# A change to a kernel

A Trainium2 kernel in raw Bass. Each change is traced through the code before it is run; then its result is given, and at the end why.

## The inputs

From the reference program:

~~~python
D_MODEL = 1024
BATCH = 1
SEQ = 512
DEPTH = 1
GRID_W = 64
CTX_LEN = 256
H_RET = 4
RET_DK = 128
RET_DV = 128
RET_W = H_RET * RET_DV
H_GDN = 4
GDN_DK = 128
GDN_DV = 128
GDN_W = H_GDN * GDN_DV
SHORT_CONV = 3
CHUNK = 128
ROPE_BASE = 10000.0
N_STATE = 2 * RET_W + 2 * GDN_W + 4 * H_GDN
N_QUERY = 2 * RET_W + 2 * GDN_W + 2 * D_MODEL
N_IN = N_STATE + N_QUERY
N_EXPERTS = 64
TOP_K = 8
N_GROUPS = 8
TOPK_GROUPS = 4
D_EXPERT = 256
D_SHARED = 256
ROUTED_SCALE = 2.5
EXPERT_BLOCK = 128
EPS = 1e-6
D_MIX = D_MODEL
CONV_CH = D_MIX // 2
CONV_WIDTH = 31
N_HEADS = 8
HEAD_DIM = (D_MIX - CONV_CH) // N_HEADS
ATTN_W = N_HEADS * HEAD_DIM
NA_ROWS = 8
NA_COLS = 16
QB_W = 16
KB_W = 32
N_EXPERTS_2 = 16
D_EXPERT_2 = 2048
EC_FACTOR = 2
N_MOD = 6
NEG_INF = -1e30
W_IN_COLS = 2 * CONV_CH + 3 * ATTN_W
_drawn_inputs = setup_inputs
def setup_inputs(seed=0):
    out = dict(first_inputs(seed))
    for name, value in second_inputs(seed + 1).items():
        if name != "x":
            out[name + "_2"] = value
    return out
def setup_inputs(seed=0):
    import zlib
    import numpy as np
    out = dict(_drawn_inputs(seed))
    spreads = {}
    factors = {'norm_mix_post': 3.65,
     'norm_ffn_post': 5.486,
     'ret_gn_w': 4.362,
     'gdn_norm_w': 4.1,
     'ctx_2': 3.268,
     'b_mod_2': 4.5,
     'norm_mix_g_2': 8.0,
     'conv_b_2': 8.0,
     'conv_ln_g_2': 8.0,
     'conv_ln_b_2': 8.0,
     'rpb_2': 8.0,
     'norm_ffn_g_2': 8.0}
    for name, (base, spread) in spreads.items():
        noise = np.random.default_rng([zlib.crc32(name.encode()), seed]).standard_normal(out[name].shape)
        drawn = base * np.exp(spread * noise) if base else spread * noise
        out[name] = jnp.asarray(drawn.astype(out[name].dtype))
    for name, factor in factors.items():
        out[name] = (out[name] * factor).astype(out[name].dtype)
    return out
~~~

## The kernel

This version passes the check below. Parts that the changes do not touch are left out, as marked.

~~~python
from contextlib import ExitStack
import concourse.bass as bass
import numpy as np
from concourse import mybir
ALU = mybir.AluOpType
ACT = mybir.ActivationFunctionType
F32 = mybir.dt.float32
I32 = mybir.dt.int32
U32 = mybir.dt.uint32
AX = mybir.AxisListType.X
EPS = 1e-6
NX, NC = 4, 2
# ... lines 13 to 54 left out
    cols, at = {}, 0
# ... lines 56 to 63 left out
        self.sem, self.unit, self.n, self.table, self.total = sem, unit, 0, {}, None
    def up(self, *step):
        self.n += self.unit
        assert self.total is None or self.n <= self.table[step], (step, self.n)
        if self.total is None:
            self.table[step] = self.n
        return self.sem, self.unit
    def at(self, *step):
        return self.sem, self.table[step] if self.total is not None else 0
# ... lines 73 to 93 left out
        self.arena, self.at, self.hi = arena, lo, hi
# ... lines 95 to 107 left out
class Kernel:
    W = 53100
    def __init__(self, nc, ctx, I, out):
        self.nc, self.I, self.out = nc, I, out
        self.S = Signals(nc, ctx)
        self.arena = ctx.enter_context(nc.sbuf_tensor("arena", [128, self.W], F32))
        self.ps = [ctx.enter_context(nc.psum_tensor(f"b{i}", [128, 512], F32)) for i in range(8)]
        cst = Area(self.arena, 0, self.W)
        self.CT = cst(NCONST)
        self.C = {k: self.CT[:, a:a + n] for k, (a, n) in CCOLS.items()}
# ... lines 118 to 125 left out
        self.base1 = cst.at
# ... lines 127 to 129 left out
        self.eps = self.tiny(1)
# ... lines 131 to 135 left out
        self.h2d2 = self.h2d.rearrange("t (h d) -> (t h) d", h=2)
        self.ovd = dram("ovd", [65, 1], I32)
        self.slotd = dram("slotd", [128, 130], I32)
    def area(self, lo, hi=None):
        return Area(self.arena, lo, hi or self.W)
    def tiny(self, n):
        self.small_at += n
        assert self.small_at <= 1024
        return self.small[:, self.small_at - n:self.small_at]
class Norm:
    def __init__(self, K, name, tiles, bufs, trash, ssc, dstT, banks, shared=True):
        self.shared = shared
        self.K, self.name, self.tiles, self.bufs, self.trash = K, name, tiles, bufs, trash
        self.ssc, self.dstT, self.banks = ssc, dstT, banks
        S = K.S
        self.mm, self.dve, self.act, self.pool = S("norm_mm"), S("norm_dve"), S("norm_act"), S("norm_pool")
# ... lines 152 to 158 left out
        e.activation(r, r, ACT.Sqrt, bias=self.K.eps, scale=1.0 / 1024).then_inc(*self.act.up(n, "rms", i))
    def scale(self, e, i):
# ... lines 161 to 223 left out
class Rows:
    def __init__(self, K, name, rows, gains, banks):
        self.K, self.name, self.rows, self.gains, self.banks = K, name, rows, gains, banks
        S = K.S
        self.mm, self.dve, self.act = S("rows_mm"), S("rows_dve"), S("rows_act")
    def spread(self, e, n):
        N = len(self.banks)
        _, j, sel, _, _ = self.rows[n]
        for h in range(2):
            i = 2 * n + h
            if i >= N:
                b = (i - N) // 2
                e.wait_ge(*(self.act if self.rows[b][3] is None else self.dve).at(self.name, b, (i - N) % 2))
            g, b = (2 * j + h) % 4, (2 * j + h) // 4
            r = slice(32 * g, 32 * g + 2)
            e.matmul(self.K.ps[self.banks[i % N]][:, :], self.K.C[sel][r, :], self.K.msb[r, b, :],
                     start=True, stop=True).then_inc(*self.mm.up(self.name, n, h))
# ... lines 241 to 247 left out
    def take_dve(self, e, n):
        dst, _, _, gain, plus = self.rows[n]
        if gain is not None:
            for h in range(2):
                cs = slice(h * 512, (h + 1) * 512)
# ... lines 253 to 261 left out
def first_rows(K):
    S, C, I, ps, msb = K.S, K.C, K.I, K.ps, K.msb
# ... lines 264 to 266 left out
    gains = ar(1024).rearrange("p (n d) -> p n d", n=1)
    ring = [ar(6144) for _ in range(3)]
    ss = K.tiny(6)
    piece = lambda k: ring[k // 3][:, (k % 3) * 2048:(k % 3 + 1) * 2048]
    came_w = [S.dma(f"modw{k}") for k in range(8)]
    came_c, came_c2, came_b, came_const = S.dma("cvec"), S.dma("cvec2"), S.dma("modb"), S.dma("consts")
    came_gain, came_x, came_cx = S.dma("gains"), S.dma("x"), S.dma("cx")
    mm, dve, act_ = S("first_mm"), S("first_dve"), S("first_act")
    rows = Rows(K, "first", [(S1c, 0, "selc", None, 0.0), (A1c, 1, "selc", 0, 1.0),
                             (S1x, 0, "selx", None, 0.0), (A1x, 1, "selx", 0, 1.0)], gains, range(3, 8))
# ... lines 277 to 279 left out
    K.norm1, K.first_mm = norm, mm
# ... lines 281 to 338 left out
def projections(K):
    S, C, I, ps, HT = K.S, K.C, K.I, K.ps, K.HT
    ar = K.area(K.keep1)
    K.FM = FM = ar(12 * 772).rearrange("p (b n) -> p b n", b=12)
    K.RK = RK = ar(3072).rearrange("p (t n) -> p t n", t=6)
    K.RV = RV = ar(3072).rearrange("p (t n) -> p t n", t=6)
    K.RQ = RQ = ar(2048).rearrange("p (t n) -> p t n", t=4)
    GABf = ar(96)
    K.GAB = GABf.rearrange("p (t n) -> p t n", t=6)
    K.keep2 = ar.at
# ... lines 349 to 355 left out
    K.lg, K.alog, K.dtb = lgs[:, 0:8], lgs[:, 8:16], lgs[:, 16:24]
    came_w = [S.dma("win0"), S.dma("win1")]
    came_ab, came_cw, came_lg = S.dma("wab"), S.dma("convw"), S.dma("decays")
    mm, dve, act_, pool_ = S("proj_mm"), S("proj_dve"), S("proj_act"), S("proj_pool")
    K.proj_act, K.proj_dve, K.proj_pool, K.came_lg = act_, dve, pool_, came_lg
    SC = 128.0 ** -0.5
    groups = []
    for ci, (kind, b0) in enumerate((("g", 0), ("v", 4), ("q", 8)), 1):
# ... lines 364 to 370 left out
    for ci, (kind, M, tiles) in enumerate((("rk", RK, 6), ("rv", RV, 6)), 4):
# ... lines 372 to 387 left out
        for i, (kind, ci, dst, where, _) in enumerate(groups):
# ... lines 389 to 412 left out
        kind, where = groups[i][0], groups[i][3]
        return 96 if kind == "ab" else where[2] if kind in ("abT", "g", "v", "q") else 512
    def take_act(e, i):
        e.wait_ge(*mm.at(i))
        e.activation(groups[i][2], ps[i % 8][:, 0:width(i)], ACT.Copy,
                     scale=SC if groups[i][0] == "rk" else 1.0).then_inc(*act_.up("out", i))
# ... lines 419 to 461 left out
    K.wrq, K.came_wrq = wr[0], came_w[0]
    K.rope_k = Rope(K, "k", RK)
    K.rope_q = Rope(K, "q", RQ)
# ... lines 465 to 467 left out
        C, S = K.C, K.S
# ... lines 469 to 489 left out
        S, I = K.S, K.I
        self.K, self.mring = K, mring
# ... lines 492 to 494 left out
        self.pieces = [(j, hf, k) for j in range(5) for hf in range(2) for k in range(8)]
        self.came = [S.dma("modp0"), S.dma("modp1")]
        self.came_b, self.out = S.dma("modbias"), S.dma("modout")
        self.mm, self.dve = S("modrow_mm"), S("modrow_dve")
# ... lines 499 to 537 left out
def by_heads(K):
    S, FM, ps = K.S, K.FM, K.ps
    ar = K.area(K.keep2)
    ar(128), ar(36)
    K.KT = KT = ar(3072).rearrange("p (h n) -> p h n", h=4)
    K.QT = QT = ar(2048).rearrange("p (h n) -> p h n", h=4)
    K.KM = KM = ar(3072).rearrange("p (t n) -> p t n", t=6)
    K.VM = VM = ar(3072).rearrange("p (t n) -> p t n", t=6)
    K.keep3 = ar.at
# ... lines 547 to 549 left out
    SC = 128.0 ** -0.5
    mm, dve, act_, pool_ = S("heads_mm"), S("heads_dve"), S("heads_act"), S("heads_pool")
    K.heads_mm, K.heads_dve, K.heads_act, K.heads_pool = mm, dve, act_, pool_
# ... lines 553 to 564 left out
        for i, (kind, t) in enumerate(groups):
# ... lines 566 to 587 left out
        kind, t = groups[i]
        if kind == "rq":
            return K.RQ[:, t, :], ps[i % 7][:, :]
        if kind in dst:
# ... lines 592 to 650 left out
    S, C, ps = K.S, K.C, K.ps
# ... lines 652 to 662 left out
    K.keep4 = ar.at
    ra = K.area(K.R0, K.R0 + 4096)
    K.RO = RO = ra(2048).rearrange("p (t n) -> p t n", t=4)
    K.GO = ra(2048).rearrange("p (t n) -> p t n", t=4)
# ... lines 667 to 669 left out
    K.LA = LA = K.tiny(48).rearrange("p (t n) -> p t n", t=6)
    K.BE = BE = K.tiny(48).rearrange("p (t n) -> p t n", t=6)
# ... lines 672 to 674 left out
    mm, dve, act_, pool_ = S("ret_mm"), S("ret_dve"), S("ret_act"), S("ret_pool")
    K.ret = (mm, dve, act_, pool_)
    orders = ((4, 5, 0, 1, 2, 3), (5, 4, 3, 2, 1, 0))
# ... lines 678 to 680 left out
    bank = {g: ps[i % 7] for i, g in enumerate(groups)}
# ... lines 682 to 735 left out
        e.activation(CD, lg, ACT.Exp, scale=128.0).then_inc(*act_.up("cd"))
# ... lines 737 to 745 left out
        e.activation(w1, w1, ACT.Exp, scale=-1.0).then_inc(*act_.up("exp"))
# ... lines 747 to 755 left out
        e.tensor_tensor(DT, DT, per_col(C["up"], 4), ALU.mult).then_inc(*dve.up("dt", 0))
# ... lines 757 to 825 left out
def delta_rule(K):
    S, C, ps = K.S, K.C, K.ps
# ... lines 828 to 838 left out
    rows = ModRows(K, mring, gw(512))
    mm, dve, act_, pool_ = S("gdn_mm"), S("gdn_dve"), S("gdn_act"), S("gdn_pool")
    K.gdn = (mm, dve, act_, pool_)
    K.modrows = rows
# ... lines 843 to 877 left out
    bank = {x: ps[i % 7] for i, x in enumerate(order)}
    before = {x: order[i - 7] for i, x in enumerate(order) if i >= 7}
# ... lines 880 to 913 left out
        kind, lv = u
# ... lines 915 to 1012 left out
    def act_large(e, n, ph):
        s, d, t = units[n]
        B = sets[n % 3]
        if ph == 0:
# ... lines 1017 to 1023 left out
            e.activation(B["ET"], B["ET"], ACT.Exp).then_inc(*act_.up(n, "ET"))
            e.wait_ge(*dve.at(n, "rest"))
            e.activation(B["neg"][:, 0:4], B["neg"][:, 0:4], ACT.Exp).then_inc(*act_.up(n, "tail"))
        elif ph == 2:
# ... lines 1028 to 1034 left out
            e.activation(h64(B["off"][half(d), :]), p[half(d), :, half(1 - d)], ACT.Copy).then_inc(*act_.up(n, "T"))
# ... lines 1036 to 1125 left out
                    e.tensor_copy(S_[d], p[:, :]).then_inc(*dve.up(n, "S"))
# ... lines 1127 to 1130 left out
                    e.tensor_tensor(S_[d], S_[d], p[:, :], ALU.add).then_inc(*dve.up(n, "S"))
# ... lines 1132 to 1167 left out
    def sp(e):
        all_of(e, *K.ret)
        for tick in range(ticks):
            if tick < len(rows.pieces):
                rows.sp(e, tick)
    return pe, dve_, act, pool, sp
def mixer_out(K):
    S, C, I, ps, HT, X = K.S, K.C, K.I, K.ps, K.HT, K.X
    RO, GO = K.RO, K.GO
    ar = K.area(K.keep1)
# ... lines 1178 to 1181 left out
    GT = ar(8192).rearrange("p (t n) -> p t n", t=4)
# ... lines 1183 to 1185 left out
    A1c, S1c = GT[:, 2, 1024:2048], GT[:, 3, 1024:2048]
    GZf, RGf = GZ.rearrange("p t n -> p (t n)"), RG.rearrange("p t n -> p (t n)")
    RYf, GYf = RYT.rearrange("p h n -> p (h n)"), GYT.rearrange("p h n -> p (h n)")
    K.KFc = KFc = RYf[:, 0:1024].rearrange("p (b n) -> p b n", b=4)
    K.VTc = VTc = RYf[:, 1024:2048].rearrange("p (t n) -> p t n", t=2)
    K.A1x, K.S1x = GYf[:, 0:1024], GYf[:, 1024:2048]
    cbufs = [GT[:, i, 1024:2048] for i in range(2)]
    K.ss2 = ss2 = K.tiny(20)
    K.H2T = K.area(K.base1)(4096).rearrange("p (k n) -> p k n", k=8)
    r1, r2, r3 = K.tiny(16), K.tiny(16), K.tiny(16)
    K.ssm = ssm = K.tiny(12)
# ... lines 1197 to 1200 left out
    MT = K.area(K.keep1)(4096).rearrange("p (k n) -> p k n", k=8)
    HTc = K.area(K.base1 + 4096)(2048).rearrange("p (k n) -> p k n", k=8)
    came_gnw, came_x, came_gain, came_rows = S.dma("gnw"), S.dma("xagain"), S.dma("gainsout"), S.dma("rows2")
    came_w = [S.dma(f"wout{i}") for i in range(3)]
    mm, dve, act_, pool_ = S("out_mm"), S("out_dve"), S("out_act"), S("out_pool")
# ... lines 1206 to 1212 stand in the diff
                               (K.A1x, 1, "selx", 0, 1.0)], gw2.rearrange("p (n d) -> p n d", n=1), range(4, 8))
    norm_c = Norm(K, "mix2c", [(cx[:, i, :], A1c, S1c, i * 128) for i in range(2)], cbufs, RGf[:, 0:1024],
# ... lines 1215 to 1218 left out
    K.norm2, K.rows_first2 = norm, rows2
    came_cx, came_gain2, K.came_h2 = S.dma("cx2"), S.dma("gains2"), S.dma("h2rows")
# ... lines 1221 to 1224 left out
    groups += [("mt", t, h) for t in range(4) for h in range(2)]
    bank = {g: ps[i % 8] for i, g in enumerate(groups)}
# ... lines 1227 to 1235 left out
    def sp(e):
# ... lines 1237 to 1239 left out
        for n in range(10):
            if n == 9:
                e.wait_ge(*mm.at("go", 3, 1))
# ... lines 1243 to 1255 stand in the diff
        rows.done(e)
        all_of(e, K.modrows.out)
        e.dma_start(K.msb, K.modd).then_inc(*came_rows.up())
        for t in range(4):
            if t == 3:
                e.wait_ge(*mm.at("wo", 3, 0))
# ... lines 1262 to 1264 left out
    def pe(e):
        all_of(e, *K.gdn[1:])
        all_of(e, K.modrows.dve)
        for i, g in enumerate(groups):
# ... lines 1269 to 1296 left out
            else:
                _, t, half = g
                e.wait_ge(*dve.at("merged", t, 1))
                for q in range(4):
                    x = e.transpose(p[:, hs(q)], GT[:, t, hs(half * 4 + q)], K.ident)
# ... lines 1302 to 1311 stand in the diff
        wo(e, 1)
        e.wait_ge(*act_.at("wo", 0, 1))
# ... lines 1314 to 1316 left out
        wo(e, 2)
        e.wait_ge(*act_.at("wo", 1, 1))
# ... lines 1319 to 1321 left out
        wo(e, 3)
# ... lines 1323 to 1326 left out
        e.wait_ge(*act_.at("wo", 3, 1))
        e.wait_ge(*act_.at("k", 1))
        rows2.spread(e, 2)
        rows2.spread(e, 3)
        e.wait_ge(*rows2.dve.at("block2", 3, 1))
        norm.transpose(e, 2)
# ... lines 1333 to 1340 stand in the diff
                x = e.matmul(ps[2 * t + c][:, :], MT[:, k, hs(t)], w[:, k, :], start=(k == 0), stop=(k == 7))
            x.then_inc(*mm.up("wo", t, c))
    def context(e, kind, i):
# ... lines 1344 to 1346 left out
        if (kind, i) == ("k", 0):
            e.wait_ge(*act_.at("wo", 2, 1))
# ... lines 1349 to 1361 left out
    def act(e):
        all_of(e, *K.gdn)
        for n in range(6):
            for t in range(4):
                e.wait_ge(*mm.at("gate", n, t))
                dst = (RG, GZ)[n][:, t, :] if n < 2 else GT[:, t, (n - 2) * 512:(n - 1) * 512]
                e.activation(dst, bank["gate", n, t][:, :], ACT.Silu if n < 2 else ACT.Sigmoid).then_inc(*act_.up("gate", n, t))
            if n == 1:
                e.wait_ge(*dve.at("sums"))
                e.activation(r2, r2, ACT.Sqrt, bias=K.eps, scale=1.0 / 128).then_inc(*act_.up("sqrt", 2))
                e.activation(r3, r3, ACT.Sqrt, bias=K.eps, scale=1.0 / 128).then_inc(*act_.up("sqrt", 3))
        for kind, dst in (("ryt", RYT), ("gyt", GYT)):
# ... lines 1374 to 1376 left out
        for t in range(4):
            e.wait_ge(*mm.at("mt", t, 0))
            e.activation(MT[:, 0:4, hs(t)], heads(bank["mt", t, 0][:, :]), ACT.Copy).then_inc(*act_.up("mt", t, 0))
# ... lines 1380 to 1384 left out
        for t in range(4):
            O = GT[:, t, 0:1024]
            for c in range(2):
                e.wait_ge(*mm.at("wo", t, c))
                e.activation(O[:, c * 512:(c + 1) * 512], ps[2 * t + c][:, :], ACT.Copy).then_inc(*act_.up("wo", t, c))
# ... lines 1390 to 1393 left out
            e.activation(ssm[:, t:t + 1], ssm[:, t:t + 1], ACT.Sqrt, bias=K.eps, scale=1.0 / 1024).then_inc(*act_.up("rms", t))
# ... lines 1395 to 1422 left out
    def dve_(e):
# ... lines 1424 to 1434 left out
        e.tensor_reduce(r3, q2, AX, ALU.add).then_inc(*dve.up("sums"))
# ... lines 1436 to 1446 left out
        for kind, dst in (("ryt", RYT), ("gyt", GYT)):
# ... lines 1448 to 1451 left out
        for t in range(4):
            for c in range(2):
                for kind, at in (("ro", 0), ("go", 1024)):
                    cs = slice(at + c * 512, at + (c + 1) * 512)
                    e.wait_ge(*mm.at(kind, t, c))
                    e.tensor_tensor(GT[:, t, cs], GT[:, t, cs], bank[kind, t, c][:, :], ALU.mult).then_inc(*dve.up(kind, t, c))
                cs = slice(c * 512, (c + 1) * 512)
# ... lines 1459 to 1461 left out
        for t in range(4):
            e.wait_ge(*mm.at("mt", t, 1))
            e.tensor_copy(MT[:, 4:8, hs(t)], heads(bank["mt", t, 1][:, :])).then_inc(*dve.up("mt", t, 1))
        e.wait_ge(*came_gain.at("out"))
# ... lines 1466 to 1509 left out
def off(ap):
    return bass.IndirectOffsetOnAxis(ap=ap, axis=0)
RANKS2 = 32
BLOCKS = 64 + RANKS2
MID = 48
MORE = 56
def experts(K):
    S, C, I, ps = K.S, K.C, K.I, K.ps
# ... lines 1518 to 1526 left out
    K.after_ring = ar.at
# ... lines 1528 to 1794 left out
    def top8(e):
# ... lines 1796 to 1810 left out
        e.tensor_tensor(o5, gj, gi, ALU.is_equal).then_inc(*dve.up("equal"))
# ... lines 1812 to 1829 left out
        for t in range(4):
            e.max_index(IX.bitcast(U32)[:, t * 8:t * 8 + 8], V8[:, t * 8:t * 8 + 8], CA[:, t, :]).then_inc(*dve.up("topi", t))
        e.wait_ge(*dve.now())
        e.tensor_copy(IXf, IX.bitcast(U32)).then_inc(*dve.up("topf"))
        e.wait_ge(*dve.now())
        e.tensor_tensor(o3(OH), per_col(C["iota64"], 32), per_row(IXf, 32, 64), ALU.is_equal).then_inc(*dve.up("onehot"))
# ... lines 1836 to 1850 left out
    def place(e):
        e.wait_ge(*mm.at("counts"))
# ... lines 1853 to 1864 left out
        e.tensor_scalar(H[0:64, :], C["iota64"][0:64, :], rcol, None, ALU.is_equal).then_inc(*dve.up("H"))
# ... lines 1866 to 1910 left out
        e.tensor_tensor(PSW, per_col(C["iota64"], 32), per_row(Pf, 32, 64), ALU.is_equal).then_inc(*dve.up("PS"))
# ... lines 1912 to 1914 left out
        for n in range(32):
            if n >= 12:
                e.wait_ge(*mm.at("table", n - 12))
            e.tensor_scalar(BS[n % 12], C["iota"], Bf[:, n:n + 1], None, ALU.is_equal).then_inc(*dve.up("BS", n))
        e.wait_ge(*mm.at("table", 31))
        e.tensor_copy(TB, ps[6][:, 0:160]).then_inc(*dve.up("TB"))
        e.wait_ge(*mm.at("table2"))
        e.tensor_scalar(E0, ps[7][:, 0:160], 0.0, 8192.0, ALU.is_equal, ALU.mult).then_inc(*dve.up("E0"))
        e.wait_ge(*dve.now())
        e.scalar_tensor_tensor(out=GI.bitcast(I32), in0=ps[7][:, 0:160], scalar=C["below"], in1=E0, op0=ALU.add, op1=ALU.add).then_inc(*dve.up("slots"))
    def dve_(e):
# ... lines 1926 to 1932 left out
        for i in range(N):
            if i == MID:
                ov_dve(e)
            e.wait_ge(*act_.at("silu", i))
            e.tensor_tensor(HD[i % 2], HD[i % 2], ps[i % 2][:, 128:256], ALU.mult).then_inc(*dve.up("hid", i))
            if i + 1 < N:
                tokens_dve(e, i + 1)
    def tokens_dve(e, i):
        e.wait_ge(*mm.at("xt", i))
        if i >= 2:
            e.wait_ge(*mm.at("gu", i - 2))
# ... lines 1944 to 1946 left out
    def gather(e, i):
        if i < N:
# ... lines 1949 to 1951 left out
            e.indirect_dma_start(XG[i % 6], None, K.h2d2, off(GI.bitcast(U32)[:, b:b + 1]), bounds_check=1023,
                                 oob_is_err=False).then_inc(*came_xg[i % 6].up(i))
    def pool(e):
# ... lines 1955 to 1964 left out
        for i in range(6):
# ... lines 1966 to 1972 stand in the diff
            if i >= 3:
                e.wait_ge(*yout[(i - 3) % 4].at(i - 3))
# ... lines 1975 to 1980 stand in the diff
    gcol, wcol = K.tiny(1), K.tiny(1)
    XG += [later(512), later(512)]
    xr, yb, hd, hdt = later(512), later(512), later(128), later(128)
    xtr = later(512).rearrange("p (c n) -> p c n", c=4)
    b_gu, b_dn, b_t, b_ht = ps[MID % 2], ps[(MID + 1) % 2], ps[6 + (MID + 1) % 2], ps[2 + MID % 2]
    def more(e):
        all_of(e, came_ov)
        return e.value_load(K.ovd[0:1, 0:1], min_val=1, max_val=MORE)
    counts = {}
    def ov_sp(e, k):
        freed(e, k, "gu")
        freed(e, k, "dn")
        if isinstance(e, Count):
            return
        counts["sp"] = n = more(e)
        e.dma_start(K.ovd[64:65, :], K.ovd[0:1, :]).then_inc(o["free"], 16)
        with e.Fori(0, n) as i:
# ... lines 1998 to 2001 left out
    def ov_end(e):
        if isinstance(e, Count):
            return
        e.wait_ge(o["free"], counts["sp"] * 16 + 16)
        e.dma_start(K.ovd[64:65, :], K.ovd[0:1, :]).then_inc(o["end"], 16)
    def ov_slots(e, gi, ws):
        e.dma_start(gcol.bitcast(I32), K.slotd[:, gi], allow_slow_non_contiguous=True).then_inc(o["idx"], 16)
        e.dma_start(wcol.bitcast(I32), K.slotd[:, ws], allow_slow_non_contiguous=True).then_inc(o["idx"], 16)
    def ov_first(e):
        if isinstance(e, Count):
# ... lines 2012 to 2025 stand in the diff
            e.wait_ge(*yout[last % 4].at(last))
            e.indirect_dma_start(K.yd[0], off(gcol.bitcast(U32)), yb, None, bounds_check=1023, oob_is_err=False,
                                 compute_op=ALU.add).then_inc(o["yw"], 16)
# ... lines 2029 to 2034 stand in the diff
        with e.Fori(0, more(e)) as i:
            e.wait_ge(o["xg"], i * 16 + 16)
            for c in range(4):
                x = e.transpose(b_t[:, hs(c)], xr[:, hs(c)], K.ident)
# ... lines 2039 to 2045 left out
            x.then_inc(o["gu"], 1)
# ... lines 2047 to 2054 left out
    def ov_dve(e):
        if isinstance(e, Count):
            return
        with e.Fori(0, more(e)) as i:
# ... lines 2059 to 2066 left out
    def ov_act(e):
        if isinstance(e, Count):
            return
        with e.Fori(0, more(e)) as i:
            e.wait_ge(o["gu"], i + 1)
# ... lines 2072 to 2074 left out
def combine(K):
    S, ps, X = K.S, K.ps, K.X
    at = K.area(K.keep1 + 8192)
    late = K.area(K.keep1 + 28672)
# ... lines 2079 to 2096 left out
    def act(e):
        begin(e)
        for t in range(4):
# ... lines 2100 to 2104 left out
            e.activation(r, r, ACT.Sqrt, bias=K.eps, scale=1.0 / 1024).then_inc(*act_.up("rms", t))
# ... lines 2106 to 2146 left out
def projections2(K):
# ... lines 2148 to 2173 left out
    def sp(e):
        for ci in range(5):
# ... lines 2176 to 2181 left out
            if ci == 2:
                e.dma_start(cw, I["convw_2"]).then_inc(*came_cw.up())
                e.dma_start(lnr, I["lnr_2"]).then_inc(*K.came_ln.up())
                e.dma_start(gain, I["gains_2"][:, 1, :]).then_inc(*came_gain.up("second"))
# ... lines 2186 to 2258 left out
def attention(K):
# ... lines 2260 to 2344 left out
    def spread(e, n):
        e.wait_ge(*dve.at("p", n))
        if n:
            copied(e, n - 1)
        for part in range(3):
            for k in range(4):
                j = part * 4 + k
                x = e.transpose(ps[3 + part][:, hs(k)], SB[n % 2][:, j // 6, hs(j % 6)], K.ident)
            x.then_inc(*mm.up("spread", n, part))
# ... lines 2354 to 2381 left out
    def act(e):
        all_of(e, *K.proj2)
        for n in range(20):
            if n < 16:
                if n >= 2:
                    e.wait_ge(*mm.at("spread", n - 2, 2))
# ... lines 2388 to 2406 left out
            if n == 5:
                e.wait_ge(*dve.at("var"))
                e.activation(v4, v4, ACT.Sqrt, bias=K.eps, scale=1.0 / 512).then_inc(*act_.up("std"))
# ... lines 2410 to 2412 left out
    def dve_(e):
        all_of(e, *K.proj2)
        for n in range(20):
            if n < 16:
                t = n % 4
                if n >= 2:
                    e.wait_ge(*mm.at("spread", n - 2, 2))
                e.wait_ge(*mm.at("scores", n))
                for i in range(2):
                    h = 2 * (n // 4) + i
                    e.wait_ge(*pool_.at("valid", h))
                    e.tensor_tensor(SB[n % 2][:, i, 0:512].rearrange("p (m n) -> p m n", m=8),
                                    ps[i][:, :].rearrange("p (m n) -> p m n", m=8),
                                    RPB[h % 4][:, 6 - 2 * t:14 - 2 * t, :], ALU.add).then_inc(*dve.up("bias", n, i))
# ... lines 2427 to 2456 left out
def mixer_out2(K):
    S, ps, X = K.S, K.ps, K.X
    YAT, YCT, YM, wo = K.YAT, K.YCT, K.YM, K.wo
# ... lines 2460 to 2476 left out
    def pe(e):
        all_of(e, *K.att)
        for i, g in enumerate(groups):
# ... lines 2480 to 2485 left out
            else:
# ... lines 2487 to 2489 left out
                for k in range(4):
                    e.matmul(p[:, :], YAT[:, k, hs(t)], wo[c][:, 4 + k, :], start=(k == 0), stop=False)
# ... lines 2492 to 2494 left out
                for k in range(4):
                    x = e.matmul(p[:, :], YCT[:, k, hs(t)], wo[c][:, k, :], start=False, stop=(k == 3))
# ... lines 2497 to 2523 left out
    def dve_(e):
# ... lines 2525 to 2529 left out
        for g in groups[4:]:
            _, t, c = g
            cs = slice(c * 512, (c + 1) * 512)
            e.wait_ge(*mm.at(*g))
            e.tensor_tensor(otmp[c], ps[bank(g)][:, :], K.G1[:, cs], ALU.mult).then_inc(*dve.up(*g))
            e.wait_ge(*dve.now())
            e.tensor_tensor(X[:, t, cs], X[:, t, cs], otmp[c], ALU.add).then_inc(*dve.up("x", t, c))
            if c:
                norm.scale(e, t)
# ... lines 2539 to 2547 left out
def experts2(K):
    S, C, I, ps, X = K.S, K.C, K.I, K.ps, K.X
    early = K.area(K.base1)
    slots = [early(4096) for _ in range(4)]
    ar = K.area(early.at)
    assert K.H2b is not None and early.at == K.keep1 + 10240
    HID = ar(1024).rearrange("p (c n) -> p c n", c=2)
    SIL = ar(1024).rearrange("p (c n) -> p c n", c=2)
    HT2 = [ar(1024).rearrange("p (c n) -> p c n", c=8) for _ in range(2)]
    Y2 = [ar(512) for _ in range(2)]
    ST = [ar(512) for _ in range(2)]
    assert ar.at <= K.keep1 + 16504
    ar = K.area(K.after2)
# ... lines 2561 to 2564 left out
    ID16, W16, IDP = ar(16), ar(16), ar(8)
    gfin, G2h, tokens = ar(1024), ar(512), K.msb.rearrange("p b n -> p (b n)")[:, 0:512]
    held = slots.pop()
# ... lines 2568 to 2573 stand in the diff
    came = [S.dma(f"ring{i}") for i in range(NR)]
    came_xg = [S.dma("xs0"), S.dma("xs1")]
    sent = S.dma("out")
    mm, dve, act_, pool_ = S("ec_mm"), S("ec_dve"), S("ec_act"), S("ec_pool")
    norm = K.norm_f
# ... lines 2579 to 2587 stand in the diff
    sums = [ps[4]] * 15 + [ps[0]]
    free_banks = (6, 7, 2, 3, 1, 5, 4)
    late = [(n, t, hf) for n in (14, 15) for t in range(4) for hf in range(2)]
    back_to = {(n, t, hf): ps[6 + hf] for n in range(14) for t in range(4) for hf in range(2)}
    back_to.update({g: ps[free_banks[i % 7]] for i, g in enumerate(late)})
    reused = {g: late[i - 7] for i, g in enumerate(late) if i >= 7}
    def opened(e):
        all_of(e, *K.mix2)
        K.rows_b2.done(e)
    def sp(e):
        all_of(e, *K.att)
        e.dma_start(K.wrt2, I["w_rt_2"].rearrange("p k n -> p (k n)")).then_inc(*K.came_wr2.up())
        for i, (kind, n, q, *part) in enumerate(pieces):
            if i == 3:
                opened(e)
                e.dma_start(tokens, I["tokens_2"]).then_inc(*came_gf.up("tokens"))
# ... lines 2604 to 2610 left out
            if i == 5:
                e.wait_ge(*pool_.at("g2h", 1))
            if i == 6:
                e.wait_ge(*mm.at("route", 3))
            if i >= NR:
                e.wait_ge(*mm.at("piece", pieces[i - NR]))
            cs = slice(part[0] * 2048, part[0] * 2048 + 2048) if part else slice(0, 4096)
            e.dma_start(slots[i % NR][:, cs], source[kind][n, q][:, cs]).then_inc(*came[i % NR].up("w", i))
# ... lines 2619 to 2628 left out
    def pe(e):
# ... lines 2630 to 2641 left out
        x.then_inc(*mm.up("columns"))
        e.wait_ge(*dve.at("columns"))
# ... lines 2644 to 2652 stand in the diff
                        e.wait_ge(*dve.at("hidT", n, 0))
                    elif n:
                        e.wait_ge(*dve.at("hidT", n - 1, 1))
                    e.wait_ge(*dve.at("hid", n, 1))
# ... lines 2657 to 2670 stand in the diff
        for half in range(2):
            if q:
                e.wait_ge(*dve.at("add", 2 * q - 2, 3, half))
# ... lines 2674 to 2684 stand in the diff
                    e.wait_ge(*dve.at("hid", n - 1, 1))
                for kb in (2 * two, 2 * two + 1):
                    for u in range(4):
                        c, hf, at_w = u // 2, u % 2, (kb % 2) * 2048 + u * 512
# ... lines 2689 to 2700 stand in the diff
                c, hi, j = fb // 8, (fb % 8) // 4, fb % 4
                for hf in range(2):
                    x = e.matmul(p[64 * hf:64 * hf + 64, :], H[:, c * 4 + j, hi * 64:hi * 64 + 64],
                                 w[:, i * 1024 + hf * 512:i * 1024 + hf * 512 + 512],
                                 start=(fb == 0), stop=(fb == 15), skip_group_check=True)
            x.then_inc(*mm.up("piece", u))
    def back(e, n):
        e.wait_ge(*dve.at("st", n))
        e.wait_ge(*dve.at("y", n))
        for t in range(4):
            for hf in range(2):
                if n >= 14:
                    if (n, t, hf) in reused:
# ... lines 2714 to 2719 stand in the diff
                    e.wait_ge(*dve.at("add", n - 1, 3, hf))
                    if n % 2 == 1:
                        e.wait_ge(*(dve if hf else act_).at("tokens", n // 2))
                else:
                    e.wait_ge(*(dve if hf else act_).at("tokens", 0))
                r = slice(64 * hf, 64 * hf + 64)
# ... lines 2726 to 2731 stand in the diff
        for n in range(17):
            if n < 16:
                if n:
                    e.wait_ge(*dve.at("hid", n - 1, 1))
                e.wait_ge(*mm.at("piece", ("g", n, 3)))
                for c in range(2):
# ... lines 2738 to 2743 stand in the diff
            e.activation(XG[t % 2], X[:, t, :], ACT.Square, accum_out=r).then_inc(*act_.up("sq", t))
            e.wait_ge(*act_.now())
            e.activation(r, r, ACT.Sqrt, bias=K.eps, scale=1.0 / 1024).then_inc(*act_.up("rms", t))
    def tokens_act(e, q):
        if q >= 2:
            e.wait_ge(*mm.at("piece", ("u", 2 * q - 3, 3)))
        e.wait_ge(*mm.at("tokens", q, 0))
        e.activation(XS[q % 2][:, 0:4, :], heads(ps[6][:, :]), ACT.Copy).then_inc(*act_.up("tokens", q))
    def tokens_dve(e, q):
        if q >= 2:
            e.wait_ge(*mm.at("piece", ("u", 2 * q - 3, 3)))
        e.wait_ge(*mm.at("tokens", q, 1))
        e.tensor_copy(XS[q % 2][:, 4:8, :], heads(ps[7][:, :])).then_inc(*dve.up("tokens", q))
    def dve_(e):
# ... lines 2758 to 2771 left out
        for i in range(8):
            top, ix = TOPV[:, 8 * i:8 * i + 8], IXr.bitcast(U32)[:, 8 * i:8 * i + 8]
# ... lines 2774 to 2779 left out
        e.tensor_copy(IXf, IXr.bitcast(U32)).then_inc(*dve.up("indices"))
        e.wait_ge(*mm.at("columns"))
        e.tensor_copy(IDP.bitcast(I32), ps[6][:, 32:40]).then_inc(*dve.up("pairs"))
        e.tensor_copy(ID16, ps[6][:, 0:16]).then_inc(*dve.up("id16"))
        e.tensor_copy(W16, ps[6][:, 16:32]).then_inc(*dve.up("columns"))
# ... lines 2785 to 2806 stand in the diff
                    e.tensor_copy(HT2[n % 2][:, c * 4:c * 4 + 4, :], heads(ps[5][:, :])).then_inc(*dve.up("hidT", n, c))
            if n > 0:
                q = n - 1
                for t in range(4):
                    for hf in range(2):
                        o = X[:, t, hf * 512:(hf + 1) * 512]
                        e.wait_ge(*mm.at("back", q, t, hf))
# ... lines 2814 to 2817 left out
                        final(e, t - 2)
            if n % 2 and n < 15:
# ... lines 2820 to 2825 stand in the diff
        e.reciprocal(r, r).then_inc(*dve.up("rms", t))
        e.wait_ge(*dve.now())
        e.wait_ge(*came_gf.end())
        e.scalar_tensor_tensor(out=X[:, t, :], in0=X[:, t, :], scalar=r, in1=gfin, op0=ALU.mult, op1=ALU.mult).then_inc(*dve.up("final", t))
    def pool(e):
        opened(e)
        e.wait_ge(*norm.pool.at("ffn2", "row", 3))
        for o in range(2):
            r = slice(64 * o, 64 * o + 64)
            e.tensor_copy(G2h[r, :], K.G2[r, o * 512:(o + 1) * 512]).then_inc(*pool_.up("g2h", o))
# ... lines 2836 to 2838 left out
        for q in range(8):
            if q >= 2:
                e.wait_ge(*mm.at("tokens", q - 2, 1))
            e.indirect_dma_start(XG[q % 2], None, K.h2d, off(IDP.bitcast(U32)[:, q:q + 1])).then_inc(*came_xg[q % 2].up(q))
    return pe, dve_, act, pool, sp
def build(nc, I, out):
    ctx = ExitStack()
    with ctx:
# ... lines 2847 to 2849 left out
        for i in range(5):
            for stage in stages:
                stage[i](Count())
# ... lines 2853 to 2874 left out
def layouts(i):
# ... lines 2876 to 2890 left out
    A["gains"] = rows(f("norm_mix_pre")[0], f("norm_mix_post")[0], f("norm_ffn_pre")[0], f("norm_ffn_post")[0])
# ... lines 2892 to 2906 left out
    wo = kq(f("w_o")[0])
    A["w_o"] = np.stack([wo[:, :, :512], wo[:, :, 512:]]).reshape(2, 128, 4096)
# ... lines 2909 to 2911 left out
    def gu(g, u):
        g, u = (m.reshape(-1, 8, 128, 2, 128) for m in (g, u))
        return np.stack([g, u], 4).reshape(-1, 8, 128, 512).transpose(0, 2, 1, 3)
    A["w_gus"] = gu(f("w_sh_gate"), f("w_sh_up"))[0]
    A["w_gu"] = gu(f("w_gate")[0], f("w_up")[0])
# ... lines 2917 to 2935 left out
    wo = kq(f("w_out_2")[0])
    A["w_out_2"] = np.stack([wo[:, :, :512], wo[:, :, 512:]])
    A["w_rt_2"] = kp(f("w_router_2")[0])
    pieces = lambda m, n: m.reshape(16, 4, n, 128, -1).transpose(0, 1, 3, 2, 4).reshape(16, 4, 128, 4096)
# ... lines 2940 to 2952 left out
~~~

## The check

Each version is built for the chip and then run in the instruction-level simulator with its race detector on. The run must end, and the outputs must be finite and agree with the reference within bounds. A version can fail by a data race, a semaphore race, a deadlock, NaN or inf, wrong values, a read of memory that it has not written, or a refusal by the build. The simulator fills memory that was never written with NaN and refuses most reads of bytes that still belong to an earlier tile.

## Change 1, to the kernel above

~~~diff
--- before.py
+++ after.py
@@ -1206,7 +1206,7 @@
     K.mix = (mm, dve, act_, pool_)
     K.came_rows = came_rows
     chunks = [I["w_in"][c] for c in range(6, 12)] + [I["w_ro"], I["w_go"], I["w_o"][0], I["w_o"][1]]
-    gains = GT[:, :, 1024:2048]
+    gains = K.area(K.base1)(4096).rearrange("p (t n) -> p t n", t=4)
     rows = Rows(K, "out", [(K.G1, 2, "selx", 1, 0.0), (K.S2, 3, "selx", None, 0.0), (K.A2, 4, "selx", 2, 1.0),
                            (K.G2, 5, "selx", 3, 0.0)], gains, range(3, 8))
     rows2 = Rows(K, "block2", [(S1c, 0, "selc", None, 0.0), (A1c, 1, "selc", 0, 1.0), (K.S1x, 0, "selx", None, 0.0),
@@ -1243,13 +1243,13 @@
             elif n >= 3:
                 e.wait_ge(*mm.at("gate", n - 3, 3))
             e.dma_start(wr[n % 3], chunks[n]).then_inc(*came_w[n % 3].up(n))
+            if n == 8:
+                e.dma_start(gains, I["gains"]).then_inc(*came_gain.up("out"))
             if n == 4:
                 e.wait_ge(*dve.at("sums"))
                 e.dma_start(X, I["x"].rearrange("(t p) d -> p t d", p=128)).then_inc(*came_x.up("again"))
                 e.dma_start(cx, I["ctx_2"].rearrange("(t p) d -> p t d", p=128)).then_inc(*came_cx.up("block2"))
         e.dma_start(wr[1], I["w_in_2"][3]).then_inc(*came_w[1].up("k"))
-        e.wait_ge(*mm.at("mt", 3, 1))
-        e.dma_start(gains, I["gains"]).then_inc(*came_gain.up("out"))
         e.wait_ge(*pool_.at("gy", 1))
         e.wait_ge(*dve.at("ry", 1))
         e.dma_start(gw2, I["gains_2"][:, 0, :]).then_inc(*came_gain2.up("first"))
@@ -1302,10 +1302,13 @@
             x.then_inc(*mm.up(*g))
         e.wait_ge(*act_.at("mt", 3, 0))
         e.wait_ge(*dve.at("mt", 3, 1))
-        for n in range(4):
-            rows.spread(e, n)
+        rows.spread(e, 0)
+        rows.spread(e, 1)
+        wo(e, 0, (0,))
+        rows.spread(e, 2)
+        rows.spread(e, 3)
+        wo(e, 0, (1,))
         rows.done(e)
-        wo(e, 0)
         e.wait_ge(*came_rows.at())
         rows2.spread(e, 0)
         rows2.spread(e, 1)
@@ -1333,8 +1336,8 @@
         for t in range(2):
             context(e, "v", t)
         norm.transpose(e, 3)
-    def wo(e, t):
-        for c in range(2):
+    def wo(e, t, cs=(0, 1)):
+        for c in cs:
             e.wait_ge(*came_w[(8 + c) % 3].at(8 + c))
             w = wr[(8 + c) % 3].rearrange("p (k n) -> p k n", k=8)
             for k in range(8):
@@ -1966,7 +1969,7 @@
             gather(e, i)
         ov_first(e)
         for i in range(N):
-            if i == MID - 3:
+            if i == MID - 1:
                 ov_pool(e, (i - 1) // 3 * 3)
             gather(e, i + 6)
             e.wait_ge(*act_.at("y", i))
@@ -1975,6 +1978,8 @@
             b = blocks[i][1]
             e.indirect_dma_start(K.yd[i % 3], off(GI.bitcast(U32)[:, b:b + 1]), Y[i % 4], None, bounds_check=1023,
                                  oob_is_err=False, compute_op=ALU.add).then_inc(*yout[i % 4].up(i))
+        if not isinstance(e, Count):
+            e.wait_ge(o["xg"], counts["pool"] * 16 + 16)
     o = {n: S("o_" + n).sem for n in ("idx", "w", "xg", "xt", "xc", "gu", "si", "hm", "ht", "hc", "dn", "yc", "yw", "free", "end")}
     came_ov = S.dma("ovn")
     pdump, pdump2 = K.tiny(1), K.tiny(1)
@@ -2012,14 +2017,15 @@
             return
         all_of(e, came_ov)
         ov_slots(e, slice(1, 2), slice(65, 66))
+        e.wait_ge(o["idx"], 32)
+        ov_rows(e)
+    def ov_rows(e):
+        e.indirect_dma_start(xr, None, K.h2d2, off(gcol.bitcast(U32)), bounds_check=1023, oob_is_err=False).then_inc(o["xg"], 16)
     def ov_pool(e, last):
         if isinstance(e, Count):
             return
-        with e.Fori(0, more(e)) as i:
-            e.wait_ge(o["idx"], i * 32 + 32)
-            e.tensor_tensor(pdump, C["below"], C["below"], ALU.add)
-            e.drain()
-            e.indirect_dma_start(xr, None, K.h2d2, off(gcol.bitcast(U32)), bounds_check=1023, oob_is_err=False).then_inc(o["xg"], 16)
+        counts["pool"] = n = more(e)
+        with e.Fori(0, n) as i:
             e.wait_ge(o["yc"], i + 1)
             e.tensor_tensor(pdump, C["below"], C["below"], ALU.add)
             e.drain()
@@ -2029,6 +2035,10 @@
             e.wait_ge(o["yw"], i * 16 + 16)
             e.tensor_tensor(pdump2, C["below"], C["below"], ALU.add).then_inc(o["free"], 16)
             ov_slots(e, bass.ds(i + 2, 1), bass.ds(i + 66, 1))
+            e.wait_ge(o["idx"], i * 32 + 64)
+            e.tensor_tensor(pdump, C["below"], C["below"], ALU.add)
+            e.drain()
+            ov_rows(e)
     def ov_pe(e):
         if isinstance(e, Count):
             return
@@ -2568,6 +2578,7 @@
     slots += [ar(4096), held, K.arena[:, K.R0:K.R0 + 4096], K.H2Tf]
     NR = len(slots)
     m4, v4 = K.tiny(4), K.tiny(4)
+    spare = [K.tiny(1), K.tiny(1)]
     AE = SIL[0:16, 0, :]
     ss2 = K.ss2
     came_gf, kept = S.dma("late2"), S.dma("h2rows2")
@@ -2579,9 +2590,11 @@
     pieces = []
     for n in range(17):
         if n < 16:
-            pieces += [(kind, n, q) for q in range(4) for kind in "gu"]
+            pieces += [(kind, n, q) for q in range(3 if n == 15 else 4) for kind in "gu"]
         if n > 0:
             pieces += [("d", n - 1, q) for q in range(4)]
+        if n == 15:
+            pieces += [("g", 15, 3), ("u", 15, 3)]
     pieces[-1:] = [("d", 15, 3, i) for i in range(2)]
     at = {u: i for i, u in enumerate(pieces)}
     source = {"g": I["w_gate_2"], "u": I["w_up_2"], "d": I["w_down_2"]}
@@ -2644,9 +2657,11 @@
         tokens_T(e, 0)
         for n in range(17):
             if n < 16:
-                gate_up(e, n)
+                gate_up(e, n, range(3 if n == 15 else 4))
             if 0 < n < 16:
                 down(e, n - 1)
+            if n == 15:
+                gate_up(e, 15, (3,))
             if n < 16:
                 for c in range(2):
                     if c:
@@ -2657,14 +2672,11 @@
                     for j in range(4):
                         x = e.transpose(ps[5][:, hs(j)], HID[:, c, hs(j)], K.ident)
                     x.then_inc(*mm.up("hidT", n, c))
-            if 0 < n < 15:
+            if 0 < n < 16:
                 back(e, n - 1)
             if n % 2 and n < 15:
                 tokens_T(e, (n + 1) // 2)
-        last_down = [u for u in pieces if u[:2] == ("d", 15)]
-        down(e, 15, last_down[:1])
-        back(e, 14)
-        down(e, 15, last_down[1:])
+        down(e, 15)
         back(e, 15)
     def tokens_T(e, q):
         e.wait_ge(*came_xg[q % 2].at(q))
@@ -2674,11 +2686,11 @@
             for j in range(4):
                 x = e.transpose(ps[6 + half][:, hs(j)], XG[q % 2][:, hs(half * 4 + j)], K.ident)
             x.then_inc(*mm.up("tokens", q, half))
-    def gate_up(e, n):
+    def gate_up(e, n, twos):
         q = n // 2
         e.wait_ge(*act_.at("tokens", q))
         e.wait_ge(*dve.at("tokens", q))
-        for two in range(4):
+        for two in twos:
             for kind, b in (("g", 0), ("u", 2)):
                 w = weights(e, (kind, n, two))
                 if two == 0 and n:
@@ -2689,12 +2701,12 @@
                         x = e.matmul(ps[b + c][64 * hf:64 * hf + 64, :], XS[q % 2][:, kb, (n % 2) * 64:(n % 2) * 64 + 64],
                                      w[:, at_w:at_w + 512], start=(kb == 0), stop=(kb == 7), skip_group_check=True)
                 x.then_inc(*mm.up("piece", (kind, n, two)))
-    def down(e, n, us=None):
+    def down(e, n):
         H, p = HT2[n % 2], sums[n]
         e.wait_ge(*dve.at("hidT", n, 1))
         if 0 < n < 15:
             e.wait_ge(*dve.at("y", n - 1))
-        for u in us or [u for u in pieces if u[:2] == ("d", n)]:
+        for u in [u for u in pieces if u[:2] == ("d", n)]:
             w, q = weights(e, u), u[2]
             for i in range(2 * u[3], 2 * u[3] + 2) if len(u) > 3 else range(4):
                 fb = 4 * q + i
@@ -2714,6 +2726,7 @@
                         e.wait_ge(*dve.at("add", *reused[n, t, hf]))
                     else:
                         e.wait_ge(*dve.at("add", 13, 3, 1))
+                        e.wait_ge(*dve.at("hidT", 15, (t + 1) // 4))
                 elif t:
                     e.wait_ge(*dve.at("add", n, t - 1, hf))
                 elif n:
@@ -2726,6 +2739,7 @@
                 e.matmul(back_to[n, t, hf][:, :], ST[n % 2][r, hs(t)], Y2[n % 2][r, :], start=True, stop=True).then_inc(*mm.up("back", n, t, hf))
     def act(e):
         opened(e)
+        e.activation(spare[0], K.eps, ACT.Exp).then_inc(*act_.up("table", 0))
         e.wait_ge(*dve.at("shifted"))
         e.activation(EXf, EXf, ACT.Exp).then_inc(*act_.up("exp"))
         tokens_act(e, 0)
@@ -2738,6 +2752,7 @@
                     e.activation(SIL[:, c, :], ps[c][:, :], ACT.Silu).then_inc(*act_.up("silu", n, c))
             if n % 2 and n < 15:
                 tokens_act(e, (n + 1) // 2)
+        e.activation(spare[1], K.eps, ACT.Sqrt, bias=K.eps, scale=1.0 / 1024).then_inc(*act_.up("table", 1))
         for t in range(4):
             r = ss2[:, 12 + t:13 + t]
             e.wait_ge(*dve.at("add", 15, t, 1))
@@ -2785,22 +2800,14 @@
         e.wait_ge(*came_gf.end())
         tokens_dve(e, 0)
         for n in range(17):
-            if n < 16:
-                e.wait_ge(*mm.at("piece", ("u", n, 3)))
-                if n:
-                    e.wait_ge(*mm.at("hidT", n - 1, 1))
-                for c in range(2):
-                    e.wait_ge(*act_.at("silu", n, c))
-                    e.tensor_tensor(HID[:, c, :], SIL[:, c, :], ps[2 + c][:, :], ALU.mult).then_inc(*dve.up("hid", n, c))
-            if n > 0:
-                q = n - 1
-                if q >= 2:
-                    e.wait_ge(*mm.at("back", q - 2, 3, 1))
-                else:
-                    e.wait_ge(*pool_.at("g2h", 1))
-                e.tensor_scalar(ST[q % 2], tokens, ID16[:, q:q + 1], W16[:, q:q + 1], ALU.is_equal, ALU.mult).then_inc(*dve.up("st", q))
-                e.wait_ge(*mm.at("piece", [u for u in pieces if u[:2] == ("d", q)][-1]))
-                e.tensor_tensor(Y2[q % 2], sums[q][:, :], G2h, ALU.mult).then_inc(*dve.up("y", q))
+            if n == 15:
+                weighted(e, 14)
+                hidden(e, 15)
+            else:
+                if n < 16:
+                    hidden(e, n)
+                if n > 0:
+                    weighted(e, n - 1)
             if n < 16:
                 for c in range(2):
                     e.wait_ge(*mm.at("hidT", n, c))
@@ -2820,6 +2827,21 @@
                 tokens_dve(e, (n + 1) // 2)
         final(e, 2)
         final(e, 3)
+    def hidden(e, n):
+        e.wait_ge(*mm.at("piece", ("u", n, 3)))
+        if n:
+            e.wait_ge(*mm.at("hidT", n - 1, 1))
+        for c in range(2):
+            e.wait_ge(*act_.at("silu", n, c))
+            e.tensor_tensor(HID[:, c, :], SIL[:, c, :], ps[2 + c][:, :], ALU.mult).then_inc(*dve.up("hid", n, c))
+    def weighted(e, q):
+        if q >= 2:
+            e.wait_ge(*mm.at("back", q - 2, 3, 1))
+        else:
+            e.wait_ge(*pool_.at("g2h", 1))
+        e.tensor_scalar(ST[q % 2], tokens, ID16[:, q:q + 1], W16[:, q:q + 1], ALU.is_equal, ALU.mult).then_inc(*dve.up("st", q))
+        e.wait_ge(*mm.at("piece", [u for u in pieces if u[:2] == ("d", q)][-1]))
+        e.tensor_tensor(Y2[q % 2], sums[q][:, :], G2h, ALU.mult).then_inc(*dve.up("y", q))
     def final(e, t):
         r = ss2[:, 12 + t:13 + t]
         e.wait_ge(*act_.at("rms", t))
~~~

### Trace

1. Hunks in order.
 - `gains`: moves from `GT[:, :, 1024:2048]` to 4096 columns at `K.base1`.
 - Gains DMA: issued after chunk 8; the `mt 3,1` wait on sp goes.
 - PE in `mixer_out`: `wo(0)` is split between row spreads.
 - Pool in `experts`: `ov_pool` runs at `MID - 1`. The `xr` gather moves to `ov_first` and to each trip's end, with a closing `xg` wait.
 - `experts2` slots: two tiny `spare` columns.
 - Pieces: g/u 15 quarter 3 goes after d 14.
 - PE loop: split `gate_up(15)`; `back(14)` before `down(15)`; new `hidT 15` wait in `back`.
 - Act: two table-warming activations.
 - DVE: `weighted` and `hidden` split out, swapped at n = 15.

2. Are the `gains` bytes free at n = 8? `early.at == K.keep1 + 10240` with `early = K.area(K.base1)` after 4 × 4096 gives keep1 = base1 + 6144, the size of a 6-tile, 8-block HT. sp's wait at n = 8 is `mm.at("gate", 5, 3)`, the last gate matmul, so HT's gate reads are over. H2T shares these bytes; its transposes are issued on PE after `rows.done(e)`. The reader waits `came_gain.at("out")`. No conflict shows.

3. What did the removed `mt 3,1` wait also order? The `gw2` load follows it and keeps `pool gy 1` and `dve ry 1`. The allocation of `gw2` is left out, so nothing is claimed there.

4. Split `wo(0)`: it writes banks 0 and 1; `rows` uses banks 3 to 7. The mt evacuations are waited on both engines beforehand. Spread of row 2, h = 1 (i = 5) waits row 0, which no `wo` blocks. Closed by the bank numbers.

5. Overflow counts. `idx`: 32 from `ov_first`, then 32 per trip; the end of trip i waits 32i + 64, which is the total then. `xg`: 16 at first, 16 per trip; PE's trip i waits 16i + 16, and the closing wait is 16n + 16. All agree. At i = 47, `last = 46 // 3 * 3 = 45`, the newest `yd[0]` accumulate issued, and `yout[45 % 4].at(45)` is waited, so the accumulates to `yd[0]` stay ordered.

6. Is `xr` overwritten while read? Trip i's new gather comes after `yw`, which follows `yc`, after the block's transposes. The last trip's gather is not consumed, and pool waits for it at the end. Whether `later` is free at `ov_first`, and who next writes `xr`, sits in lines left out.

7. Does pool at 47 stall? It has waited `act y 46`. Act's place for the overflow loop is left out; no verdict from it.

8. Piece order in `experts2`: sp streams g/u 15 q0–2, d 14 q0–3, g/u 15 q3, then d 15. PE consumes `gate_up(15, range(3))`, `down(14)`, `gate_up(15, (3,))`, then `down(15)`: the same order. The open groups in banks 0–3 are interrupted only by `sums[14] = ps[4]`, another bank.

9. DVE at n = 15: `weighted(14)` waits d 14's last piece, which PE issues before g/u 15 q3; then `hidden(15)` waits u 15 q3. PE then waits `hid 15,1`. No cycle. The old order would have asked for u 15 q3 first, and PE's `down(14)` does not depend on it, so the swap is harmless.

10. Now `back(14)`. Formerly it ran after `down(15, last_down[:1])`, whose first wait is `dve.at("hidT", 15, 1)`. That wait now stands after `back(14)`. What replaces it is `e.wait_ge(*dve.at("hidT", 15, (t + 1) // 4))`.

11. The banks by hand: `late` lists (14,0,0), (14,0,1), (14,1,0), (14,1,1), (14,2,0), (14,2,1), (14,3,0), …; `free_banks = (6, 7, 2, 3, 1, 5, 4)`. So i = 0..6 map to banks 6, 7, 2, 3, 1, 5, 4. Bank 5 goes to (14,2,1).

12. The new wait's value: t = 0, 1, 2 give (t + 1) // 4 = 0; only t = 3 gives 1. So the write to bank 5 at t = 2, hf = 1 waits `hidT 15,0` only. `hidT 15,1` is first waited at i = 6, which writes bank 4.

13. Who uses bank 5 then? PE's `e.transpose(ps[5][:, hs(j)], HID[:, c, hs(j)], K.ident)` for c = 1 fills it, and DVE's `e.tensor_copy(HT2[n % 2][:, c * 4:c * 4 + 4, :], heads(ps[5][:, :])).then_inc(*dve.up("hidT", n, c))` reads it, signalling `hidT 15,1`.

14. Does another wait order that copy before the matmul? Between the c = 1 transposes and (14,2,1), PE waits `st 14`, `y 14`, `add 13,3,1` and `hidT 15,0`. On DVE, `weighted(14)` and the n = 14 adds precede `hidden(15)`, and `hidT 15,0` precedes `hidT 15,1`. All are earlier DVE steps than the copy. `reused` waits begin at i = 7. Nothing closes it.

15. The Trainium skill's PSUM page states that a TensorE write and a VectorE read on one bank and quadrant must be kept apart by a semaphore and that the hardware does not arbitrate. The back matmul `start=True` writes all 128 partitions × 512 columns of bank 5, over what the copy reads. Only five matmuls separate them, and no semaphore does.

16. Other banks of `back(14)`: 2 and 3 are read by `hidden(15)`, done by `hid 15,1`; bank 1 by Silu, which `hid` waited; 4 by `y 14`; 6 and 7 by earlier adds up to `add 13,3,1`. Each is ordered.

17. Act additions: `spare[0]` and `spare[1]` are separate tiny columns read by nobody, and `K.eps` is long written. The new `act_` increments are in act's program order. Harmless.

18. Weighing: the counts and the ring order hold. The one defect on printed lines is bank 5: the PE write of `back(14,2,1)` has no order against the DVE copy `hidT 15,1`. It is there on every run of the program order, and a race detector should report it even if timing lets the copy win. A race is forecast, ahead of any wrong values it could cause.

Verdict before the run: it fails with a data race (chance of passing: 4 in 100).

### Result

The version failed with a data race.

~~~text
PsumBankConflict: PSUM bank conflict (core 0): PE WRITE(b5) and the earlier DVE READ(b5) both use PSUM bank 5, partitions 0-31, and nothing orders them: the earlier instruction is DVE instruction #1494 and engine PE is only synchronized with DVE instructions through #1493.
Prior Instruction I-14429 : DVE TensorCopy wait:S[ec_mm]>=354 out=[dt.float32@arena_set+33865:[[53100, 128], [1, 512]]] in=[dt.float32@b5_set:[[512, 128], [1, 512]]]  update:S[ec_dve]++1
Current Instruction I-11140 :  PE Matmult wait:S[ec_dve]>=247 out=[dt.float32@b5_set:[[512, 128], [1, 512]]] in=[dt.float32@arena_set+3432777:[[53100, 64], [1, 512]], dt.float32@arena_set+3434057:[[53100, 64], [1, 128]]] start_tensor_calc=True stop_tensor_calc=True tile_size=(64, 128) tile_position=(64, 0)  update:S[ec_mm]++1
  Fil
~~~

## Trying a fix

Steps 12 to 14 found this fault. DVE #1494 is the `hidT 15,1` copy from `b5`; PE's `ec_dve>=247` reaches only #1493, `hidT 15,0`. The matmul is (14,2,1), matching `tile_position=(64, 0)`. Its wait must name copy 1; (14,0,0) to (14,2,0) avoid bank 5.

~~~diff
--- before.py
+++ after.py
@@ -2727,5 +2727,5 @@
                     else:
                         e.wait_ge(*dve.at("add", 13, 3, 1))
-                        e.wait_ge(*dve.at("hidT", 15, (t + 1) // 4))
+                        e.wait_ge(*dve.at("hidT", 15, (2 * t + hf) // 5))
                 elif t:
                     e.wait_ge(*dve.at("add", n, t - 1, hf))
~~~

For indices 0 to 6, `(2 * t + hf) // 5` is 0 through (14,2,0) and 1 from (14,2,1), so bank 5 is written after its last copy. DVE makes that copy before the n = 14 adds and needs only transposes already issued, so no cycle forms. Counts and space stay. The reordered tail, `down(15)` and `back(15)`, could hide a second fault, but its printed banks are each ordered by a wait. Chance of passing: 91 in 100.

The patched version passed the check.

The passing run bears out that indices 0 to 4 need no further wait and that the later copy is awaited before (14,2,1). The patch cures the fault without extra order: `back(14)` keeps its new place, and no other printed place needs the same mend. The run took every hunk together, so none is proven alone, and the patched version was not run on a chip.

## Why change 1 failed

The Trainium skill's PSUM page decides it: a TensorE write and a VectorE read in one bank and quadrant need ordering, which the hardware does not supply. Before the change, `down(15, last_down[:1])` waited for the last copy ahead of all of `back(14)`. On a chip the hazard is real: nothing but timing would keep the copy ahead of the write. The failing version was not run there.

The trace in hindsight. The forecast of a data race was right, and by the true cause. Steps 10 to 14 decided it, and 10 to 13 hold. Step 14 reaches the right end, but its "n = 14 adds" before `hidden(15)` can only be the adds made in pass n = 14, which carry the name `add 13`. The adds named `add 14` come after `hidden(15)` and after both copies, since the pass n = 15 takes `q = n - 1`. Recounted, keep1 = base1 + 6144, `last` = 45, `idx` 32i + 64 and `xg` 16n + 16 all stand. Steps 2, 3, 6 and 7 leaned partly on lines left out (the HT shape, `gw2`, `later`, act's overflow place). The patched version keeps those hunks, and the check finds no fault in them. Step 18's point that the detector reports the pair even if the copy comes first is borne out: the message calls the DVE read the earlier one.

To carry over. When a wait is moved behind reordered work and replaced by one that depends on a loop index, tabulate for each trip which buffer, here a PSUM bank, is written and which earlier use of it the wait covers.
